# A change to a kernel

A Trainium2 kernel in raw Bass. Each change is traced through the code before it is run; then its result is given, and at the end why.

## The inputs

From the reference program:

~~~python
D_MODEL = 1024
BATCH = 1
SEQ = 1024
DEPTH = 1
ATTN_HEADS = 16
ATTN_KV_HEADS = 4
ATTN_HEAD_DIM = 64
ATTN_GROUPS = ATTN_HEADS // ATTN_KV_HEADS
ATTN_WIDTH = ATTN_HEADS * ATTN_HEAD_DIM
ATTN_KV_WIDTH = ATTN_KV_HEADS * ATTN_HEAD_DIM
WINDOW = 128
ATTN_BLOCK = 128
MLSTM_HEADS = 8
MLSTM_QK_DIM = 64
MLSTM_V_DIM = 128
MLSTM_QK_WIDTH = MLSTM_HEADS * MLSTM_QK_DIM
MLSTM_V_WIDTH = MLSTM_HEADS * MLSTM_V_DIM
MLSTM_CHUNK = 64
CONV_WIDTH = 4
FORGET_BIAS_LO = 3.0
FORGET_BIAS_HI = 6.0
M_INIT = -1e30
RMS_EPS = 1e-6
SPLIT_SIZES = (ATTN_WIDTH, ATTN_KV_WIDTH, ATTN_KV_WIDTH, ATTN_WIDTH,
               MLSTM_QK_WIDTH, MLSTM_QK_WIDTH, MLSTM_V_WIDTH, MLSTM_HEADS, MLSTM_HEADS,
               MLSTM_V_WIDTH, MLSTM_V_WIDTH, D_MODEL, D_MODEL)
SPLIT_IDX = tuple(sum(SPLIT_SIZES[:i + 1]) for i in range(len(SPLIT_SIZES) - 1))
PROJ_WIDTH = sum(SPLIT_SIZES)
F_GATE_OFFSET = sum(SPLIT_SIZES[:8])
kernel_name = 'hybrid_swa_sink_mlstm_gated_merge'
def setup_inputs(seed: int = 0) -> dict:
    key = jax.random.key(seed)
    ks = jax.random.split(key, 12)
    nrm = jax.random.normal
    x = nrm(ks[0], (BATCH, SEQ, D_MODEL), jnp.float32)
    norm_w = 1.0 + 0.02 * nrm(ks[1], (DEPTH, D_MODEL), jnp.float32)
    w_in = nrm(ks[2], (DEPTH, D_MODEL, PROJ_WIDTH), jnp.float32) * (D_MODEL ** -0.5)
    b_in = 0.01 * nrm(ks[3], (DEPTH, PROJ_WIDTH), jnp.float32)
    b_in = b_in.at[:, F_GATE_OFFSET:F_GATE_OFFSET + MLSTM_HEADS].add(
        jnp.linspace(FORGET_BIAS_LO, FORGET_BIAS_HI, MLSTM_HEADS, dtype=jnp.float32))
    attn_sinks = 0.5 * nrm(ks[4], (DEPTH, ATTN_HEADS), jnp.float32)
    conv_w = nrm(ks[5], (DEPTH, CONV_WIDTH, 2 * MLSTM_QK_WIDTH), jnp.float32) * (CONV_WIDTH ** -0.5)
    conv_b = 0.01 * nrm(ks[6], (DEPTH, 2 * MLSTM_QK_WIDTH), jnp.float32)
    mlstm_norm_w = 1.0 + 0.02 * nrm(ks[7], (DEPTH, MLSTM_V_WIDTH), jnp.float32)
    w_branch_attn = nrm(ks[8], (DEPTH, ATTN_WIDTH, D_MODEL), jnp.float32) * (ATTN_WIDTH ** -0.5)
    w_branch_mlstm = nrm(ks[9], (DEPTH, MLSTM_V_WIDTH, D_MODEL), jnp.float32) * (MLSTM_V_WIDTH ** -0.5)
    w_out = nrm(ks[10], (DEPTH, D_MODEL, D_MODEL), jnp.float32) * (D_MODEL ** -0.5)
    final_norm_w = 1.0 + 0.02 * nrm(ks[11], (D_MODEL,), jnp.float32)
    return {'x': x, 'norm_w': norm_w, 'w_in': w_in, 'b_in': b_in, 'attn_sinks': attn_sinks,
            'conv_w': conv_w, 'conv_b': conv_b, 'mlstm_norm_w': mlstm_norm_w,
            'w_branch_attn': w_branch_attn, 'w_branch_mlstm': w_branch_mlstm,
            'w_out': w_out, 'final_norm_w': final_norm_w}
def setup_inputs(seed=0):
    import zlib
    import numpy as np
    out = dict(_drawn_inputs(seed))
    spreads = {}
    factors = {'norm_w': 6.757,
     'attn_sinks': 200.0,
     'conv_b': 64.0,
     'mlstm_norm_w': 110.849,
     'final_norm_w': 22.621}
    for name, (base, spread) in spreads.items():
        noise = np.random.default_rng([zlib.crc32(name.encode()), seed]).standard_normal(out[name].shape)
        drawn = base * np.exp(spread * noise) if base else spread * noise
        out[name] = __import__('jax').numpy.asarray(drawn.astype(out[name].dtype))
    for name, factor in factors.items():
        out[name] = (out[name] * factor).astype(out[name].dtype)
    return out
~~~

## The kernel

This version passes the check below. Parts that the changes do not touch are left out, as marked.

~~~python
import concourse.bass as bass
from concourse import mybir
from contextlib import ExitStack
F32 = mybir.dt.float32
F32R = mybir.dt.float32r
BF16 = mybir.dt.bfloat16
I8 = mybir.dt.int8
ALU = mybir.AluOpType
ACT = mybir.ActivationFunctionType
AXX = mybir.AxisListType.X
ds = bass.ds
P = 128
D = 1024
T = 1024
KT = D // P
NB = T // P
HEADS, KV, HD = 16, 4, 64
GR = HEADS // KV
MH, MK, MV = 8, 64, 128
PAIRS = MH // 2
EPS = 1e-6
NEG = -1e30
BANK = 512
KB = 1024
# ... lines 25 to 27 left out
R_NORM, R_MNORM, R_CONVW, R_CONVB, ROWS = 68, 76, 84, 116, 124
STD_TILES, BA, BM, BO = 5, 5, 13, 21
GATES = 1
TERMS = 3
MMS = 2 * KT * TERMS
KH = KT // 2
PRODUCT = KH * TERMS
PAIR = 7 * PRODUCT
WPAIRS = 32
OPAIRS = NB // 2
# ... lines 38 to 48 left out
def later(i):
# ... lines 50 to 66 left out
def build(nc, x, norm_w, w_in, b_in, sinks, conv_w, conv_b, mnorm_w, wba, wbm, w_out, fnorm_w, out):
    ctx = ExitStack()
    with ctx:
        def sem(name):
            return ctx.enter_context(nc.semaphore(name))
        BASE = 16512
        H_AT = BASE
        W_AT = H_AT + 112 * KB
        EV_AT = W_AT + 34 * KB
        M_AT = EV_AT + 8 * KB
        kept = [M_AT + 43744]
        def at(name, offset, shape, dt=F32):
            return nc.alloc_sbuf_tensor_at(name, shape, dt, offset=offset)
# ... lines 80 to 100 left out
        o11, o_s2, o12, o22, o_s3, o_s1, o_s4 = [h_block(name, n) for n, name in
                                                  enumerate(("o11", "o_s2", "o12", "o22", "o_s3", "o_s1", "o_s4"))]
        def h_full(name, n, part):
            return at(name, H_AT + 16 * KB * n + 8 * KB * part, [P, KH, BANK])
# ... lines 105 to 111 stand in the diff
        w22 = at("w22", W_AT + 6 * KB, [P, KH, P])
        t1 = at("t1", W_AT + 8 * KB, [P, KH, P])
        t2 = at("t2", W_AT + 10 * KB, [P, KH, P])
# ... lines 115 to 119 left out
        ring0, ring1 = ring(0, 26), ring(1, 30)
        w_raw = [at(f"w_raw{s}", W_AT + 4 * KB * s, [P, KT, P]) for s in range(2)]
        w_hi = [at(f"w_hi{s}", W_AT + o * KB, [P, KT, P], F32R) for s, o in enumerate((16, 8, 24))]
# ... lines 123 to 132 stand in the diff
        g_f = at("g_f", M_AT + 4096, [MH, T])
        f12 = at("f12", M_AT + 8224, [P, KH, BANK])
        s4_sum = at("s4_sum", M_AT + 20512, [P, KH, BANK])
# ... lines 136 to 173 left out
        merged = at("merged", M_AT, [P, KT, T])
        o_t2 = at("o_t2", M_AT + 32768, [P, KH, P])
        x_more = at("x_more", M_AT + 35488, [P, 2, T])
# ... lines 177 to 190 left out
        sumsq = sb("sumsq", [P, 2 * NB])
# ... lines 192 to 203 left out
        pair_norm = sb("pair_norm", [P, 2])
        den = sb("den", [P, 2])
# ... lines 206 to 211 stand in the diff
        FRESH = 6
        X = [4, 5, 6, 7]
        O_BANKS = [(4, 5, 6, 7), (2, 3, 0, 1)]
# ... lines 215 to 220 left out
        scr_end = nc.dram_tensor("ends_scratch", [2, MH * NB, 1], F32).ap()
        scr_before = nc.dram_tensor("before_scratch", [MH, NB], F32).ap()
# ... lines 223 to 229 stand in the diff
        vectors_in = sem("vectors_in")
        x_in = [sem(f"x_in{t}") for t in range(NB)]
        gate_slot_clear = sem("gate_slot_clear")
        w_in_sem = [sem(f"w_landed{s}") for s in range(2)]
        w_split = sem("w_split")
        tile_done = sem("tile_done")
# ... lines 236 to 269 left out
        sum_made = sem("sum_made")
        w1_hi = sem("w1_hi")
        w2_hi = sem("w2_hi")
        w3_hi = sem("w3_hi")
        w4_hi = sem("w4_hi")
        w5_hi = sem("w5_hi")
        w6_hi = sem("w6_hi")
        w7_hi = sem("w7_hi")
        w1_ready = sem("w1_ready")
        w2_ready = sem("w2_ready")
        w3_ready = sem("w3_ready")
        w4_ready = sem("w4_ready")
        w5_ready = sem("w5_ready")
        w6_ready = sem("w6_ready")
        w7_ready = sem("w7_ready")
        p1_done = sem("p1_done")
        p2_done = sem("p2_done")
        p3_done = sem("p3_done")
        p4_done = sem("p4_done")
        p5_done = sem("p5_done")
        p6_done = sem("p6_done")
        p7_done = sem("p7_done")
        a_copied = sem("a_copied")
        b_out = sem("b_out")
        c_out = sem("c_out")
        c11_out = sem("c11_out")
        c12_out = sem("c12_out")
        c21_out = sem("c21_out")
        c22_out = sem("c22_out")
# ... lines 299 to 352 left out
        wo_sum = sem("wo_sum")
        wo_stored = sem("wo_stored")
        um_free = sem("um_free")
        wo_again = [sem(f"wo_again{n}") for n in range(3)]
        wo_hi_ready = sem("wo_hi_ready")
        wo_split = sem("wo_split")
        merged_ready = sem("merged_ready")
        merged_rest = sem("merged_rest")
        res_sumsq = sem("res_sumsq")
        res_var = sem("res_var")
        res_root = sem("res_root")
        y_ready = sem("y_ready")
        y_out = [sem(f"y_out{s}") for s in range(2)]
        passed = sem("passed")
        sp_passed = sem("sp_passed")
# ... lines 368 to 375 stand in the diff
            return q_T[:, j, token_half(h)]
        def z_dest(j, h):
# ... lines 378 to 383 stand in the diff
            return mz[:, j, token_half(h)]
        def ua_part(k):
# ... lines 386 to 397 left out
        block = ctx.enter_context(nc.Block())
# ... lines 399 to 401 left out
        x_rows = x.rearrange("(t p) d -> p t d", p=P)
        wo_rows = w_out.rearrange("(k p) n -> p k n", p=P)
        out_rows = out.rearrange("(t p) d -> p t d", p=P)
        @block.sync
        def _(sp):
            for t in range(4):
                sp.dma_start(xs[:, t, :], x_rows[:, t, :]).then_inc(x_in[t], 16)
            for row, src in ((R_Q, b_in[0:MI0]), (R_O, b_in[MO0:GM0 + D]), (R_NORM, norm_w),
                             (R_MNORM, mnorm_w), (R_CONVB, conv_b)):
                rows = src.shape[0] // P
# ... lines 412 to 520 left out
            sp.wait_ge(p3_done, WPAIRS)
            u_block(2, scr_m, UM_f[:, 2, 1], um_in)
            def weights(t0, tiles):
                cols = [c if isinstance(c, int) else sp.snap(c) for _, _, c in tiles]
                need = [n if isinstance(n, int) else sp.snap(n) for n in (t0 + j - 1 for j, _, _ in tiles)]
                for (j, src, _), c, n in zip(tiles, cols, need):
                    sp.wait_ge(w_split, n)
                    sp.sem_inc(sp_passed, 1)
                    s = slot(BA + j)
                    sp.dma_start(w_raw[s][:], src[:, :, ds(c, P)]).then_inc(w_in_sem[s], 16)
# ... lines 531 to 533 left out
            def output_weights():
                sp.wait_ge(tile_done, BM)
# ... lines 536 to 574 stand in the diff
            sp.wait_ge(v_out, 16 * 2)
            sp.wait_ge(ga_out, 16 * KV)
            sp.wait_ge(gm_out, 16 * PAIRS)
        @block.gpsimd
        def _(pool):
# ... lines 580 to 664 left out
            for j in range(2):
                s = slot(BA + j)
                pool.wait_ge(first_w_hi, j + 1)
                if j == 0:
                    pool.wait_ge(p2_done, WPAIRS)
                if j == 1:
                    pool.wait_ge(ua_ready, KT)
                nc.gpsimd.tensor_tensor(flat(w_lo[s][:]), flat(w_raw[s][:]), flat(w_hi[s][:]).bitcast(F32), ALU.subtract)\
                    .then_inc(w_split, 1)
            def split_tiles(i):
                for j in range(2):
                    s, t = slot(BA + j), BA + 2 * i + j
                    pool.wait_ge(w_in_sem[s], landed(BA + j) + 16 * i)
                    pool.wait_ge(tile_done, t - 1)
                    split(flat(w_raw[s][:]), flat(w_hi[s][:]), flat(w_lo[s][:]))
            with pool.Fori(1, KT) as i:
# ... lines 681 to 717 stand in the diff
            def dense(t, s, lo, hi, gate=None, halves=False):
                for m in range(lo, hi):
# ... lines 720 to 730 left out
                if hi == MMS:
                    mm.then_inc(tile_done, 1)
# ... lines 733 to 786 left out
            def turn_attention_v(n):
                pe.wait_ge(tile_out, 4 + n)
                for c in range(NB):
                    mm = nc.tensor.transpose(ps[:, X[2 * n + c // 4], (c % 4) * P:(c % 4 + 1) * P],
                                             ev[:, n, c * P:(c + 1) * P], ident[:])
# ... lines 792 to 799 stand in the diff
                    mm = nc.tensor.matmul(ps[:, bank, :], w[:, k, :], h[:, k, :], start=(m == 0), stop=(m == PRODUCT - 1))
                return mm
            def product_1(i, lo, hi):
                if lo == 0:
                    pe.wait_ge(w1_ready, i + 1)
# ... lines 805 to 808 left out
            def product_6(i, lo, hi):
                if lo == 0:
                    pe.wait_ge(w6_ready, i + 1)
# ... lines 812 to 1005 left out
            def branch_a_step(i):
                if not later(i):
                    pe.wait_ge(c22_out, WPAIRS)
                branch(BA + 2 * i, 1, ua_part, None if later(i) else ua_landed)
                if not later(i):
                    pe.wait_ge(c12_out, WPAIRS)
# ... lines 1012 to 1015 left out
                branch(BM + 1 + 2 * i, 0, um_part, None, final(i, KT // 2))
            ended(pe, KT // 2, branch_m_step)
# ... lines 1018 to 1062 stand in the diff
        @block.scalar
        def _(act):
            A = nc.scalar.activation
            def squares_of(t):
                act.wait_ge(x_in[t], 16)
                act.drain()
                A(ev[:, 0, :], xs[:, t, :], ACT.Square, accum_out=sumsq[:, t:t + 1]).then_inc(x_sumsq, 1)
# ... lines 1070 to 1072 left out
            def high_parts(half):
                for k in range(KT):
                    act.wait_ge(x_turned, KT * half + k + 1)
                    A(H[half][k // KH][0][:, k % KH, :], ps[:, BANKS[half][k], :], ACT.Copy,
                      scale=par[:, R_NORM + k:R_NORM + k + 1]).then_inc(hT_hi_ready, 1)
# ... lines 1078 to 1303 left out
            def mlstm_step(p):
# ... lines 1305 to 1409 left out
                def sum_squares(c):
                    act.drain()
                    act.wait_ge(m_den, 8 * p + c + 1)
                    for j in range(2):
                        if j:
                            act.drain()
                        ins = A(junk[:], v1[:, c, j, 0:MV], ACT.Square, scale=den_inv[:, c, j:j + 1],
                                accum_out=sumsq[:, 2 * c + j:2 * c + j + 1])
                    return ins
                for c in range(NB):
# ... lines 1420 to 1426 left out
                    if c:
                        act.wait_ge(m_state, 8 * p + c)
                        for j in range(2):
                            ins = A(inter[:, j, :], ps[:, X[3], j * (MV + 1):(j + 1) * (MV + 1)], ACT.Copy,
                                    scale=tok_gate[:, c, 1, j:j + 1])
# ... lines 1432 to 1460 left out
            def gate_tanh_of(j, n):
                act.wait_ge(gate_in[j], 16 * n)
                A(ev[:, j, :], ev[:, j, :], ACT.Tanh, scale=0.5).then_inc(gate_tanh, 1)
            act.wait_ge(gm_out, 16 * PAIRS)
            def branch_a_step(i):
# ... lines 1466 to 1472 left out
                if not final(i, KT // 2):
                    for j in range(2):
                        A(UM[:, ds(i, 1), 0, j, :], UM_f[:, ds(i, 1), 1, j, :], ACT.Copy).then_inc(um_hi, 1)
                else:
                    act.wait_ge(mu_ready, PAIRS)
# ... lines 1478 to 1488 stand in the diff
                    act.wait_ge(tile_out, BM - 1 + n)
                else:
                    act.wait_ge(merged_ready, n - 1)
# ... lines 1492 to 1588 stand in the diff
            def variance(t):
                dve.wait_ge(x_sumsq, t + 1)
                V.tensor_scalar(rstd[:, t:t + 1], sumsq[:, t:t + 1], 1.0 / D, EPS, ALU.mult, ALU.add).then_inc(x_var, 1)
# ... lines 1592 to 1594 left out
            def normalised(t):
                inverse_root(t)
                dve.drain()
                V.tensor_scalar(xs[:, t, :], xs[:, t, :], rstd[:, t:t + 1], None, ALU.mult).then_inc(x_norm, 1)
            def low_parts(half):
                for k in range(KT):
                    hi, lo = H[half][k // KH]
                    dve.wait_ge(hT_hi_ready, KT * half + k + 1)
                    V.scalar_tensor_tensor(lo[:, k % KH, :], ps[:, BANKS[half][k], :], par[:, R_NORM + k:R_NORM + k + 1],
                                           hi[:, k % KH, :].bitcast(F32), ALU.mult, ALU.subtract).then_inc(hT_lo_ready, 1)
# ... lines 1605 to 1984 left out
            def branch_a_step(i):
                for j in range(2):
# ... lines 1987 to 1993 left out
                    V.tensor_tensor(lo, full, hi.bitcast(F32), ALU.subtract).then_inc(um_ready, 1)
                    dve.wait_ge(gate_tanh, n + 1)
                    dve.wait_ge(tile_done, BA + 1 + n)
# ... lines 1997 to 2005 stand in the diff
                if n == 2:
                    dve.wait_ge(wo_in, 16 * 4)
                    V.tensor_tensor(f_s1[:], f_o21[:], f_o22[:], ALU.add).then_inc(wo_sum, 1)
# ... lines 2009 to 2024 stand in the diff
                    ins = V.scalar_tensor_tensor(ev[:, j, part], ev[:, j, part], 1.0, dense_ps(BM + j)[:, part],
                                                 ALU.add, ALU.mult)
# ... lines 2027 to 2030 left out
                if last:
                    gated(slice(0, 2 * P)).then_inc(merged_ready, 1)
                else:
# ... lines 2034 to 2058 stand in the diff
                V.tensor_tensor(r, sumsq[:, 2 * j:2 * j + 1], sumsq[:, 2 * j + 1:2 * j + 2], ALU.add)
                dve.drain()
                V.tensor_scalar(r, r, 1.0 / D, EPS, ALU.mult, ALU.add).then_inc(res_var, 1)
# ... lines 2062 to 2122 stand in the diff
    import concourse.bacc as bacc
    from concourse.bass_utils import run_bass_kernel_spmd
    ins = {"x": x[0], "norm_w": norm_w[0], "w_in": w_in[0], "b_in": b_in[0], "attn_sinks": attn_sinks[0],
# ... lines 2126 to 2138 left out
~~~

## The check

Each version is built for the chip and then run in the instruction-level simulator with its race detector on. The run must end, and the outputs must be finite and agree with the reference within bounds. A version can fail by a data race, a semaphore race, a deadlock, NaN or inf, wrong values, a read of memory that it has not written, or a refusal by the build. The simulator fills memory that was never written with NaN and refuses most reads of bytes that still belong to an earlier tile. The race detector takes semaphore waits and drains, with what follows from them, as order. Queue order serves between TensorE's matmuls and transposes, except in the row-tile case below; on another engine it does not order a compute instruction's write after an earlier compute instruction's read, whatever the distance. It also counts as data races, when nothing orders them, two engines on one PSUM bank and 32-partition quadrant, reads included; two matmuls from different row tiles of one tiling mode into one bank and quadrant; and two Pool instructions in which different Q7 cores both read or both write the same 16 partitions, the cores being counted from each operand's start partition. A wait on an engine's compute instruction covers its earlier compute instructions. Most reads of SBUF or PSUM bytes last written under another tensor's name are refused, padding included.

## Change 1, to the kernel above

~~~diff
--- before.py
+++ after.py
@@ -105,7 +105,9 @@
         f_o11, f_o12, f_o22 = h_full("f_o11", 0, 1), h_full("f_o12", 2, 1), h_full("f_o22", 3, 1)
         f_o21, f_s1, f_s3 = h_full("f_o21", 1, 1), h_full("f_s1", 1, 0), h_full("f_s3", 1, 1)
         f_s2, f_s4 = h_full("f_s2", 1, 1), h_full("f_s4", 1, 0)
-        f_again = [h_full(f"f_again{n}", n, 1) for n in (4, 5, 6)]
+        s3_hi = at("s3_hi", H_AT + 32 * KB, [P, KH, BANK], F32R)
+        s3_lo = at("s3_lo", H_AT + 24 * KB, [P, KH, BANK], F32R)
+        f_again = [h_full(f"f_again{n}", n, 1) for n in (5, 6)]
         w11 = at("w11", W_AT, [P, KH, P])
         w21 = at("w21", W_AT + 2 * KB, [P, KH, P])
         w12 = at("w12", W_AT + 4 * KB, [P, KH, P])
@@ -123,10 +125,12 @@
         w_lo = [at(f"w_lo{s}", W_AT + (o + 4) * KB, [P, KT, P], F32R) for s, o in enumerate((16, 8, 24))]
         um_hi67 = at("um_hi67", W_AT + 26 * KB, [P, 2, T], F32R)
         o_ring = [(at(f"o_ring{n}_hi", W_AT + o * KB, [P, KH, P], F32R),
-                   at(f"o_ring{n}_lo", W_AT + (o + 2) * KB, [P, KH, P], F32R)) for n, o in enumerate((8, 12, 16, 20, 26))]
+                   at(f"o_ring{n}_lo", W_AT + (o + 2) * KB, [P, KH, P], F32R)) for n, o in enumerate((8, 12, 4, 26, 30))]
         o_t1 = at("o_t1", W_AT + 24 * KB, [P, KH, P])
-        o_t3 = at("o_t3", W_AT + 30 * KB, [P, KH, P])
-        o_t4 = at("o_t4", W_AT + 32 * KB, [P, KH, P])
+        o_t3 = at("o_t3", W_AT, [P, KH, P])
+        o_t4 = at("o_t4", W_AT + 2 * KB, [P, KH, P])
+        fnw = at("fnw", W_AT + 16 * KB, [P, T])
+        squares = at("squares", W_AT + 20 * KB, [P, BANK])
         ev = at("ev", EV_AT, [P, 2, T])
         xs = at("xs", M_AT, [P, NB, T])
         g_i = at("g_i", M_AT, [MH, T])
@@ -206,6 +210,7 @@
         den_inv = sb("den_inv", [P, NB, 2])
         gate_T = sb("gate_T", [P, 4, MH, NB])
         c_in_order = at("c_in_order", kept[0], [P, T])
+        x_early = at("x_early", kept[0], [P, T])
         c_split = sb("c_split", [P, T], F32R)
         ps = ctx.enter_context(nc.psum_tensor("ps", [P, 8, BANK], F32))
         BANKS = [[0, 2, 4, 5, 6, 7, 1, 3], [4, 5, 1, 3, 6, 7, 4, 5]]
@@ -223,7 +228,8 @@
         scr_decay = nc.dram_tensor("decay_scratch", [MH * NB, 1], F32).ap()
         scr_u = nc.dram_tensor("u_scratch", [KT, P, T], F32).ap()
         scr_m = nc.dram_tensor("m_scratch", [KT, P, T], F32).ap()
-        scr_s = nc.dram_tensor("s_scratch", [3, P, KH, BANK], F32).ap()
+        scr_s = nc.dram_tensor("s_scratch", [2, P, KH, BANK], F32).ap()
+        scr_split = nc.dram_tensor("s_split_scratch", [2, P, KH, BANK], F32).ap()
         scr_a = nc.dram_tensor("ga_scratch", [KT, P, T], F32).ap()
         scr_g = nc.dram_tensor("gm_scratch", [KT, P, T], F32).ap()
         params_in = sem("params_in")
@@ -368,8 +374,6 @@
         def merged_part(half, o, j):
             n = 2 * o + j
             return merged[:, KH * half:KH * half + KH, n * P:(n + 1) * P]
-        fnw = w_raw[0][:].rearrange("p k n -> p (k n)")
-        squares = w_raw[1][:].rearrange("p k n -> p (k n)")
         def token_half(h):
             return slice(h * BANK, (h + 1) * BANK)
         def q_part(j, h):
@@ -378,6 +382,19 @@
             return silu_z[:, j, token_half(h)]
         def ev_part(j, h):
             return ev[:, j, token_half(h)]
+        def y_part(o, j, h, half=True):
+            part = slice(2 * h, 2 * h + 2) if half else slice(0, 4)
+            if o == 0:
+                return ev[:, j, :].rearrange("p (a n) -> p a n", a=4)[:, part, :]
+            return merged[:, 4 * j + part.start:4 * j + part.stop, 2 * P * (o - 1):2 * P * o]
+        def x_part(o, j, h):
+            rows = x_more[:, j, :] if o else x_early[:] if j else ev[:, 0, :]
+            return rows.rearrange("p (a n) -> p a n", a=4)[:, 2 * h:2 * h + 2, :]
+        def out_part(t, h, half):
+            rows = out_rows[:, t, :].rearrange("p (a n) -> p a n", a=4)
+            return rows[:, 2 * h:2 * h + 2, :] if half else rows
+        def o_bank(bank):
+            return ps[:, bank, :].rearrange("p (a n) -> p a n", a=2)
         def raw_part(j, h):
             return raw[:, j, 3 + h * BANK:3 + (h + 1) * BANK]
         def mz_dest(j, h):
@@ -536,39 +553,46 @@
                 for half, dst in ((0, f_o11), (0, f_o21), (1, f_o22), (1, f_o12)):
                     first = BANK if dst in (f_o21, f_o22) else 0
                     sp.dma_start(dst[:], wo_rows[:, KH * half:KH * half + KH, first:first + BANK]).then_inc(wo_in, 16)
-            def keep_sum(n, made, f):
-                sp.wait_ge(wo_sum, made)
-                sp.dma_start(scr_s[n], f[:]).then_inc(wo_stored, 16)
             for i in range(KT // 2):
                 weights(BM + 2 * i, [(0, wbm_cols, 2 * P * i), (1, wbm_cols, P + 2 * P * i)])
                 if i == 0:
                     output_weights()
-                if i == 1:
-                    keep_sum(1, 1, f_s1)
-                    keep_sum(0, 2, f_s3)
                 if i == 2:
-                    keep_sum(2, 4, f_s4)
-            sp.wait_ge(w_split, BO)
-            sp.dma_start(fnw, fnorm_w.partition_broadcast(P)).then_inc(vectors_in, 16)
-            sp.wait_ge(wo_stored, 16 * 3)
-            for n in range(3):
-                sp.wait_ge(um_free, n + 1)
-                sp.dma_start(f_again[n][:], scr_s[n]).then_inc(wo_again[n], 16)
+                    sp.wait_ge(wo_sum, 1)
+                    sp.dma_start(scr_s[0], f_s1[:]).then_inc(wo_stored, 16)
+                    sp.wait_ge(wo_hi_ready, 1)
+                    sp.dma_start(scr_split[0], s3_hi[:].bitcast(F32)).then_inc(wo_stored, 16)
+                    sp.wait_ge(wo_sum, 3)
+                    sp.dma_start(scr_split[1], s3_lo[:].bitcast(F32)).then_inc(wo_stored, 16)
+            sp.wait_ge(wo_sum, 5)
+            sp.dma_start(scr_s[1], f_s4[:]).then_inc(wo_stored, 16)
+            sp.dma_start(x_early[:], x_rows[:, 1, :]).then_inc(x_in[1], 16)
+            sp.wait_ge(merged_ready, KT - 1)
+            sp.dma_start(ev[:, 0, :], x_rows[:, 0, :]).then_inc(x_in[0], 16)
+            sp.wait_ge(wo_stored, 16 * 4)
+            sp.wait_ge(um_free, 1)
+            for part in range(2):
+                sp.dma_start(o_s3[part][:].bitcast(F32), scr_split[part]).then_inc(wo_again[0], 16)
+            for n in range(2):
+                sp.wait_ge(um_free, n + 2)
+                sp.dma_start(f_again[n][:], scr_s[n]).then_inc(wo_again[n + 1], 16)
             sp.wait_ge(tile_done, BO)
             for j in range(2):
-                sp.dma_start(x_more[:, j, :], x_rows[:, j, :]).then_inc(x_in[j], 16)
+                sp.dma_start(x_more[:, j, :], x_rows[:, 2 + j, :]).then_inc(x_in[2 + j], 16)
+            sp.dma_start(fnw[:], fnorm_w.partition_broadcast(P)).then_inc(vectors_in, 16)
             for o in range(OPAIRS):
                 last = o == OPAIRS - 1
+                if o and not last:
+                    for j in range(2):
+                        sp.wait_ge((c21_out, c22_out)[j], WPAIRS + o + 1)
+                        sp.dma_start(x_more[:, j, :], x_rows[:, 2 * o + j + 2, :]).then_inc(x_in[2 * o + j + 2], 16)
                 for j in range(2):
-                    if not last:
-                        sp.wait_ge((c21_out, c12_out)[j], WPAIRS + o + 1)
-                        sp.dma_start(x_more[:, j, :], x_rows[:, 2 * o + j + 2, :]).then_inc(x_in[j], 16)
                     sp.wait_ge(y_ready, 2 * o + j + 1)
-                    part = slice(0, BANK) if last and j == 1 else slice(0, D)
-                    sp.dma_start(out_rows[:, 2 * o + j, part], ev[:, j, part]).then_inc(y_out[j], 16)
+                    half = last and j == 1
+                    sp.dma_start(out_part(2 * o + j, 0, half), y_part(o, j, 0, half)).then_inc(y_out[j], 16)
                 if last:
                     sp.wait_ge(y_ready, NB + 1)
-                    sp.dma_start(out_rows[:, NB - 1, BANK:D], ev[:, 1, BANK:D]).then_inc(y_out[1], 16)
+                    sp.dma_start(out_part(NB - 1, 1, True), y_part(o, 1, 1, True)).then_inc(y_out[1], 16)
             for s in range(2):
                 sp.wait_ge(y_out[s], 16 * (NB // 2 + s))
                 sp.wait_ge(k_out[s], 16)
@@ -681,37 +705,42 @@
                 split_tiles(i)
             def sub(dst, a, b):
                 return nc.gpsimd.tensor_tensor(dst, a, b, ALU.subtract)
-            for o in range(OPAIRS):
+            def o_sum(dst, half_a, a, half_b, b, o, part):
+                right = merged_part(half_b, o, b) if half_b is not None else b
+                return sub(dst[:, part, :], merged_part(half_a, o, a)[:, part, :], right[:, part, :])
+            every, early, late = slice(0, KH), slice(0, KH - 1), slice(KH - 1, KH)
+            pool.wait_ge(merged_ready, KH)
+            o_sum(o_t1, 0, 1, 0, 0, 0, every).then_inc(sum_made, 1)
+            pool.wait_ge(w1_hi, WPAIRS + 1)
+            sub(o_ring[0][1][:], merged_part(0, 0, 0), o_ring[0][0][:].bitcast(F32)).then_inc(w1_ready, 1)
+            pool.wait_ge(merged_ready, KT - 1)
+            pool.drain()
+            o_sum(o_t2, 1, 1, None, o_t1, 0, early)
+            o_sum(o_t3, 1, 1, 0, 1, 0, early)
+            pool.drain()
+            o_sum(o_t4, 1, 0, None, o_t2, 0, early)
+            pool.wait_ge(merged_ready, KT)
+            o_sum(o_t2, 1, 1, None, o_t1, 0, late).then_inc(sum_made, 1)
+            o_sum(o_t3, 1, 1, 0, 1, 0, late).then_inc(sum_made, 1)
+            pool.drain()
+            o_sum(o_t4, 1, 0, None, o_t2, 0, late).then_inc(sum_made, 1)
+            pool.wait_ge(w6_hi, WPAIRS + 1)
+            sub(o_ring[1][1][:], o_t2[:], o_ring[1][0][:].bitcast(F32)).then_inc(w6_ready, 1)
+            pool.wait_ge(merged_rest, 1)
+            for o in range(1, OPAIRS):
                 i = WPAIRS + o
-                w11_o, w12_o = merged_part(0, o, 0), merged_part(0, o, 1)
-                w21_o, w22_o = merged_part(1, o, 0), merged_part(1, o, 1)
-                pool.wait_ge(merged_ready, KH)
-                if o:
-                    pool.wait_ge(merged_rest, 1)
-                    pool.wait_ge(w5_ready, i)
-                sub(o_t1[:], w12_o, w11_o).then_inc(sum_made, 1)
-                if o:
-                    pool.drain()
-                    sub(o_t2[:], w22_o, o_t1[:]).then_inc(sum_made, 1)
-                pool.wait_ge(w1_hi, i + 1)
-                sub(o_ring[0][1][:], w11_o, o_ring[0][0][:].bitcast(F32)).then_inc(w1_ready, 1)
-                if o == 0:
-                    pool.wait_ge(merged_ready, KT)
-                    pool.drain()
-                    sub(o_t2[:], w22_o, o_t1[:]).then_inc(sum_made, 1)
+                pool.wait_ge(w7_ready, i)
+                o_sum(o_t3, 1, 1, 0, 1, o, every).then_inc(sum_made, 1)
+                pool.wait_ge(w5_ready, i)
+                o_sum(o_t1, 0, 1, 0, 0, o, every).then_inc(sum_made, 1)
+                pool.drain()
+                pool.wait_ge(w6_ready, i)
+                o_sum(o_t2, 1, 1, None, o_t1, o, every).then_inc(sum_made, 1)
+                pool.drain()
+                pool.wait_ge(w4_ready, i)
+                o_sum(o_t4, 1, 0, None, o_t2, o, every).then_inc(sum_made, 1)
                 pool.wait_ge(w6_hi, i + 1)
                 sub(o_ring[1][1][:], o_t2[:], o_ring[1][0][:].bitcast(F32)).then_inc(w6_ready, 1)
-                if o:
-                    pool.wait_ge(w7_ready, i)
-                else:
-                    pool.wait_ge(tile_done, BO)
-                sub(o_t3[:], w22_o, w12_o).then_inc(sum_made, 1)
-                if o:
-                    pool.wait_ge(w4_ready, i)
-                sub(o_t4[:], w21_o, o_t2[:]).then_inc(sum_made, 1)
-                if o == 0:
-                    pool.wait_ge(w3_hi, i + 1)
-                    sub(o_ring[4][1][:], w22_o, o_ring[4][0][:].bitcast(F32)).then_inc(w3_ready, 1)
         @block.tensor
         def _(pe):
             W_SLOT = (0, 1, 2, 1, 0)
@@ -792,8 +821,10 @@
                 mm.then_inc(v_turned, 1)
             pe.wait_ge(s1_made, 1)
             turn_attention_v(0)
-            def terms(bank, weights, tokens, lo, hi):
+            def terms(bank, weights, tokens, lo, hi, late=None):
                 for m in range(lo, hi):
+                    if late is not None and m == PRODUCT - TERMS:
+                        late()
                     k, term = divmod(m, TERMS)
                     w = weights[(0, 0, 1)[term]]
                     h = tokens[(0, 1, 0)[term]]
@@ -1018,45 +1049,40 @@
             def output_pair(o):
                 i = WPAIRS + o
                 bank_a, bank_b, bank_c, bank_d = O_BANKS[o % 2]
-                def output_2():
-                    pe.wait_ge(w2_ready, i + 1)
-                    if o >= 2:
-                        pe.wait_ge(c12_out, i - 1)
-                    terms(bank_c, o_ring[2], o12, 0, PRODUCT).then_inc(p2_done, 1)
+                def w2_rest():
+                    pe.wait_ge(w2_ready, i + 2)
                 pe.wait_ge(w1_ready, i + 1)
                 if o == 0:
                     pe.wait_ge(wo_split, 4)
                 if o == 1:
                     pe.wait_ge(tile_out, BO)
                 if o >= 2:
-                    pe.wait_ge(c21_out, i - 1)
+                    pe.wait_ge(c12_out, i - 1)
                 terms(bank_a, o_ring[0], o11, 0, PRODUCT).then_inc(p1_done, 1)
                 if o == 0:
-                    output_2()
+                    pe.wait_ge(w2_ready, i + 1)
+                    terms(bank_c, o_ring[2], o12, 0, PRODUCT, late=w2_rest).then_inc(p2_done, 1)
                 pe.wait_ge(w6_ready, i + 1)
-                if o >= 2:
-                    pe.wait_ge(c22_out, i - 1)
                 terms(bank_b, o_ring[1], o_s2, 0, PRODUCT).then_inc(p6_done, 1)
                 if o:
-                    output_2()
-                pe.wait_ge(w7_ready, i + 1)
-                if o >= 2:
-                    pe.wait_ge(c_out, i - 1)
-                if o == 0:
-                    pe.wait_ge(wo_split, 5)
-                terms(bank_d, o_ring[3], o_s3, 0, PRODUCT).then_inc(p7_done, 1)
+                    pe.wait_ge(w2_ready, i + 2)
+                    terms(bank_c, o_ring[2], o12, 0, PRODUCT).then_inc(p2_done, 1)
                 pe.wait_ge(w4_ready, i + 1)
                 pe.wait_ge(a_copied, i + 1)
                 terms(bank_a, o_ring[0], o22, 0, PRODUCT).then_inc(p4_done, 1)
+                pe.wait_ge(w7_ready, i + 1)
+                if o == 0:
+                    pe.wait_ge(wo_again[0], 16 * 2)
+                terms(bank_d, o_ring[3], o_s3, 0, PRODUCT).then_inc(p7_done, 1)
                 pe.wait_ge(w5_ready, i + 1)
                 pe.wait_ge(b_out, i + 1)
                 if o == 0:
-                    pe.wait_ge(wo_split, 6)
+                    pe.wait_ge(wo_split, 5)
                 terms(bank_b, o_ring[1], o_s1, 0, PRODUCT).then_inc(p5_done, 1)
                 pe.wait_ge(w3_ready, i + 1)
                 pe.wait_ge(c11_out, i + 1)
                 if o == 0:
-                    pe.wait_ge(wo_split, 7)
+                    pe.wait_ge(wo_split, 6)
                 terms(bank_c, o_ring[4], o_s4, 0, PRODUCT).then_inc(p3_done, 1)
             for o in range(OPAIRS):
                 output_pair(o)
@@ -1478,11 +1504,8 @@
                     for j in range(2):
                         A(um_hi67[:, j, :], mz[:, j, :], ACT.Copy).then_inc(um_hi, 1)
             ended(act, KT // 2, branch_a_step)
-            def output_high(n, made, block, f):
-                act.wait_ge(wo_sum, made)
-                if n == 3:
-                    act.wait_ge(wo_stored, 16 * 3)
-                A(block[0][:], f[:], ACT.Copy).then_inc(wo_hi_ready, 1)
+            def output_high(hi, f):
+                A(hi[:], f[:], ACT.Copy).then_inc(wo_hi_ready, 1)
             for n in range(KT):
                 i, j = divmod(n, 2)
                 if n < 2:
@@ -1492,97 +1515,115 @@
                 gate_row(j, scr_g, n)
                 if n >= 1:
                     gate_tanh_of((n - 1) % 2, KT // 2 + (n - 1) // 2 + 1)
-                if n == 5:
-                    output_high(0, 3, o11, f_o11)
-                    output_high(1, 4, o12, f_o12)
+                if n == 3:
+                    act.wait_ge(wo_sum, 2)
+                    output_high(s3_hi, f_s3)
+                if n == 4:
+                    output_high(o11[0], f_o11)
+                    output_high(o22[0], f_o22)
                 if n == 6:
-                    output_high(2, 4, o22, f_o22)
-                    output_high(3, 4, o_s2, f_s2)
+                    act.wait_ge(wo_stored, 16 * 3)
+                    output_high(o12[0], f_o12)
             gate_tanh_of(1, KT)
+            act.wait_ge(wo_stored, 16 * 4)
+            output_high(o_s2[0], f_s2)
             def o_high(n, src):
                 return A(o_ring[n][0][:], src, ACT.Copy)
+            def sums_made(o, first_pair, later):
+                act.wait_ge(sum_made, 4 * (WPAIRS + o) + (later if o else first_pair))
             def o_high_1(o):
                 if o == 0:
+                    act.wait_ge(merged_ready, KH)
                     act.wait_ge(tile_done, BO - 1)
                 else:
+                    act.wait_ge(merged_rest, 1)
                     act.wait_ge(p4_done, WPAIRS + o)
                 o_high(0, merged_part(0, o, 0)).then_inc(w1_hi, 1)
-            def o_high_6(o):
-                act.wait_ge(sum_made, 4 * (WPAIRS + o) + 2)
-                if o:
-                    act.wait_ge(p5_done, WPAIRS + o)
-                o_high(1, o_t2[:]).then_inc(w6_hi, 1)
             def o_high_2(o):
-                if o:
-                    act.wait_ge(p2_done, WPAIRS + o)
-                else:
-                    act.wait_ge(merged_ready, KT)
-                    act.wait_ge(tile_done, BO)
+                act.wait_ge(merged_rest, 1)
+                act.wait_ge(p2_done, WPAIRS + o)
                 o_high(2, merged_part(1, o, 0)).then_inc(w2_hi, 1)
-            def o_high_7(o):
-                act.wait_ge(sum_made, 4 * (WPAIRS + o) + 3)
-                if o:
-                    act.wait_ge(p7_done, WPAIRS + o)
-                o_high(3, o_t3[:]).then_inc(w7_hi, 1)
+            def first_high_2(part):
+                A(o_ring[2][0][:, part, :], merged_part(1, 0, 0)[:, part, :], ACT.Copy).then_inc(w2_hi, 1)
             def o_high_3(o):
                 if o:
                     act.wait_ge(p3_done, WPAIRS + o)
                 o_high(4, merged_part(1, o, 1)).then_inc(w3_hi, 1)
             def o_high_4(o):
-                act.wait_ge(sum_made, 4 * (WPAIRS + o) + 4)
+                sums_made(o, 4, 4)
                 act.wait_ge(p1_done, WPAIRS + o + 1)
                 o_high(0, o_t4[:]).then_inc(w4_hi, 1)
             def o_high_5(o):
+                sums_made(o, 1, 2)
                 act.wait_ge(p6_done, WPAIRS + o + 1)
                 o_high(1, o_t1[:]).then_inc(w5_hi, 1)
+            def o_high_6(o):
+                sums_made(o, 2, 3)
+                if o:
+                    act.wait_ge(p5_done, WPAIRS + o)
+                o_high(1, o_t2[:]).then_inc(w6_hi, 1)
+            def o_high_7(o):
+                sums_made(o, 3, 1)
+                if o:
+                    act.wait_ge(p7_done, WPAIRS + o)
+                else:
+                    act.wait_ge(tile_done, BO)
+                o_high(3, o_t3[:]).then_inc(w7_hi, 1)
             def again_high(n, block):
-                act.wait_ge(wo_again[n], 16)
+                act.wait_ge(wo_again[n + 1], 16)
                 A(block[0][:], f_again[n][:], ACT.Copy).then_inc(wo_hi_ready, 1)
-            def square(o, n, j, half):
-                part = token_half(half)
-                act.wait_ge((c11_out, c21_out, c22_out, c12_out)[n], WPAIRS + o + 1)
-                A(squares[:, part], ev[:, j, part], ACT.Square, accum_out=sumsq[:, 2 * j + half:2 * j + half + 1])\
-                    .then_inc(res_sumsq, 1)
+            def square(o, done, j, half):
+                act.wait_ge(done, WPAIRS + o + 1)
+                n = 2 * j + half
+                A(squares[:].rearrange("p (a n) -> p a n", a=2), y_part(o, j, half), ACT.Square,
+                  accum_out=sumsq[:, n:n + 1]).then_inc(res_sumsq, 1)
             def res_root_of(o, j):
                 act.wait_ge(res_var, 2 * o + j + 1)
                 A(rstd[:, j:j + 1], rstd[:, j:j + 1], ACT.Sqrt).then_inc(res_root, 1)
-            act.wait_ge(merged_ready, KH)
             o_high_1(0)
-            o_high_2(0)
+            act.wait_ge(merged_ready, KT - 1)
+            act.wait_ge(w_split, BO - 1)
+            first_high_2(slice(0, KH - 1))
+            act.wait_ge(merged_ready, KT)
+            first_high_2(slice(KH - 1, KH))
             o_high_6(0)
             for o in range(OPAIRS):
                 last = o == OPAIRS - 1
                 act.wait_ge(p1_done, WPAIRS + o + 1)
+                if o == 0:
+                    act.wait_ge(merged_rest, 1)
+                A(y_part(o, 1, 0), o_bank(O_BANKS[o % 2][0]), ACT.Copy, scale=0.5).then_inc(a_copied, 1)
+                o_high_4(o)
                 if o:
-                    act.wait_ge(y_out[0], 16 * o)
-                A(ev[:, 0, 0:BANK], ps[:, O_BANKS[o % 2][0], :], ACT.Copy, scale=0.5).then_inc(a_copied, 1)
-                if o == 0:
-                    again_high(0, o_s3)
+                    res_root_of(o - 1, 1)
+                else:
                     o_high_7(0)
-                    again_high(1, o_s1)
-                o_high_4(o)
+                    o_high_3(0)
+                    again_high(0, o_s1)
                 o_high_5(o)
                 if o == 0:
-                    o_high_3(0)
-                    again_high(2, o_s4)
+                    again_high(1, o_s4)
+                    o_high_1(1)
                 if not last:
-                    act.wait_ge(merged_rest, 1)
                     o_high_2(o + 1)
-                square(o, 0, 0, 0)
+                if o:
+                    act.wait_ge(res_sumsq, 4 * o)
+                square(o, c11_out, 0, 0)
+                if o and not last:
+                    o_high_1(o + 1)
                 if not last:
-                    o_high_1(o + 1)
-                square(o, 1, 0, 1)
+                    o_high_7(o + 1)
+                act.wait_ge(res_sumsq, 4 * o + 1)
+                square(o, c21_out, 0, 1)
+                res_root_of(o, 0)
                 if not last:
                     o_high_6(o + 1)
-                act.wait_ge(res_sumsq, 4 * o + 2)
-                square(o, 2, 1, 1)
-                res_root_of(o, 0)
-                if not last:
-                    o_high_7(o + 1)
-                square(o, 3, 1, 0)
-                res_root_of(o, 1)
+                square(o, c22_out, 1, 1)
                 if not last:
                     o_high_3(o + 1)
+                act.wait_ge(res_sumsq, 4 * o + 3)
+                square(o, c12_out, 1, 0)
+            res_root_of(OPAIRS - 1, 1)
         @block.vector
         def _(dve):
             V = nc.vector
@@ -1997,9 +2038,12 @@
                     V.scalar_tensor_tensor(merged[:, ds(n, 1), :].rearrange("p a n -> p (a n)"), ev[:, j, :], 1.0,
                                            dense_ps(BA + j), ALU.add, ALU.mult).then_inc(tile_out, 1)
             ended(dve, KT // 2, branch_a_step)
-            def output_low(n, block, f):
+            def output_low(n, lo, hi, f):
                 dve.wait_ge(wo_hi_ready, n)
-                V.tensor_tensor(block[1][:], f[:], block[0][:].bitcast(F32), ALU.subtract).then_inc(wo_split, 1)
+                return V.tensor_tensor(lo[:], f[:], hi[:].bitcast(F32), ALU.subtract)
+            def first_low_2(part):
+                V.tensor_tensor(o_ring[2][1][:, part, :], merged_part(1, 0, 0)[:, part, :],
+                                o_ring[2][0][:, part, :].bitcast(F32), ALU.subtract).then_inc(w2_ready, 1)
             for n in range(KT):
                 i, j = divmod(n, 2)
                 last = n == KT - 1
@@ -2009,16 +2053,20 @@
                     dve.drain()
                     V.tensor_tensor(f_s3[:], f_o11[:], f_o21[:], ALU.subtract).then_inc(wo_sum, 1)
                 if n == 4:
-                    dve.wait_ge(wo_stored, 16 * 2)
+                    output_low(1, s3_lo, s3_hi, f_s3).then_inc(wo_sum, 1)
+                if n == 5:
+                    dve.wait_ge(wo_stored, 16 * 3)
                     V.tensor_tensor(f_s2[:], f_s1[:], f_o11[:], ALU.subtract).then_inc(wo_sum, 1)
                     dve.drain()
                     V.tensor_tensor(f_s4[:], f_o12[:], f_s2[:], ALU.subtract).then_inc(wo_sum, 1)
                 if n == 6:
-                    output_low(1, o11, f_o11)
-                    output_low(2, o12, f_o12)
-                if n == 7:
-                    output_low(3, o22, f_o22)
-                    output_low(4, o_s2, f_s2)
+                    output_low(2, o11[1], o11[0], f_o11).then_inc(wo_split, 1)
+                    output_low(3, o22[1], o22[0], f_o22).then_inc(wo_split, 1)
+                if last:
+                    output_low(4, o12[1], o12[0], f_o12).then_inc(wo_split, 1)
+                    output_low(5, o_s2[1], o_s2[0], f_s2).then_inc(wo_split, 1)
+                    dve.wait_ge(w2_hi, WPAIRS + 1)
+                    first_low_2(slice(0, KH - 1))
                 dve.wait_ge(gate_tanh, KT + n + 1)
                 dve.wait_ge(tile_done, BM + 1 + n)
                 def gated(part):
@@ -2034,25 +2082,26 @@
                     gated(slice(0, T)).then_inc(merged_ready, 1)
             def o_low(n, src):
                 return V.tensor_tensor(o_ring[n][1][:], src, o_ring[n][0][:].bitcast(F32), ALU.subtract)
+            def o_low_1(o):
+                dve.wait_ge(w1_hi, WPAIRS + o + 1)
+                o_low(0, merged_part(0, o, 0)).then_inc(w1_ready, 1)
             def o_low_2(o):
-                dve.wait_ge(w2_hi, WPAIRS + o + 1)
+                dve.wait_ge(w2_hi, WPAIRS + o + 2)
                 o_low(2, merged_part(1, o, 0)).then_inc(w2_ready, 1)
-            def o_low_7(o):
-                dve.wait_ge(w7_hi, WPAIRS + o + 1)
-                o_low(3, o_t3[:]).then_inc(w7_ready, 1)
+            def o_low_3(o):
+                dve.wait_ge(w3_hi, WPAIRS + o + 1)
+                o_low(4, merged_part(1, o, 1)).then_inc(w3_ready, 1)
             def o_low_4(o):
                 dve.wait_ge(w4_hi, WPAIRS + o + 1)
                 o_low(0, o_t4[:]).then_inc(w4_ready, 1)
             def o_low_5(o):
                 dve.wait_ge(w5_hi, WPAIRS + o + 1)
                 o_low(1, o_t1[:]).then_inc(w5_ready, 1)
-            def o_low_3(o):
-                dve.wait_ge(w3_hi, WPAIRS + o + 1)
-                o_low(4, merged_part(1, o, 1)).then_inc(w3_ready, 1)
+            def o_low_7(o):
+                dve.wait_ge(w7_hi, WPAIRS + o + 1)
+                o_low(3, o_t3[:]).then_inc(w7_ready, 1)
             def half_of(bank, dst, src):
-                return V.scalar_tensor_tensor(dst, ps[:, bank, :], 0.5, src, ALU.mult, ALU.add)
-            def x_part(j, h):
-                return x_more[:, j, token_half(h)]
+                return V.scalar_tensor_tensor(dst, o_bank(bank), 0.5, src, ALU.mult, ALU.add)
             def scaled(o, j):
                 r = rstd[:, j:j + 1]
                 dve.wait_ge(res_sumsq, 4 * o + 2 * j + 2)
@@ -2062,61 +2111,69 @@
                 dve.wait_ge(res_root, 2 * o + j + 1)
                 V.reciprocal(r, r)
                 dve.drain()
-                for part in (slice(0, BANK), slice(BANK, D)) if o == OPAIRS - 1 and j == 1 else (slice(0, D),):
-                    V.scalar_tensor_tensor(ev[:, j, part], ev[:, j, part], r, fnw[:, part], ALU.mult, ALU.mult)\
-                        .then_inc(y_ready, 1)
-            dve.wait_ge(vectors_in, 16 * 4)
-            o_low_2(0)
+                halves = o == OPAIRS - 1 and j == 1
+                for h in range(2 if halves else 1):
+                    y = y_part(o, j, h, halves)
+                    w = fnw[:].rearrange("p (a n) -> p a n", a=4)
+                    w = w[:, 2 * h:2 * h + 2, :] if halves else w
+                    V.scalar_tensor_tensor(y, y, r, w, ALU.mult, ALU.mult).then_inc(y_ready, 1)
+            dve.wait_ge(w2_hi, WPAIRS + 2)
+            first_low_2(slice(KH - 1, KH))
             gated(slice(2 * P, T)).then_inc(merged_rest, 1)
-            output_low(5, o_s3, f_again[0])
-            o_low_7(0)
             dve.drain()
             for o in range(OPAIRS):
                 i = WPAIRS + o
                 bank_a, bank_b, bank_c, bank_d = O_BANKS[o % 2]
                 last = o == OPAIRS - 1
-                if o:
-                    o_low_4(o)
+                c11, c21, c12, c22 = y_part(o, 0, 0), y_part(o, 0, 1), y_part(o, 1, 0), y_part(o, 1, 1)
+                dve.wait_ge(x_in[2 * o], 16 * 2)
                 dve.wait_ge(a_copied, i + 1)
+                half_of(bank_a, c11, x_part(o, 0, 0))
+                o_low_4(o)
+                if o == 0:
+                    o_low_7(0)
+                    o_low_3(0)
+                else:
+                    scaled(o - 1, 1)
                 dve.wait_ge(p6_done, i + 1)
-                if o:
-                    dve.wait_ge(y_out[1], 16 * o)
-                half_of(bank_b, ev_part(1, 0), ev_part(0, 0)).then_inc(b_out, 1)
+                half_of(bank_b, c12, c12).then_inc(b_out, 1)
                 if o == 0:
-                    o_low_4(0)
-                    output_low(6, o_s1, f_again[1])
+                    output_low(6, o_s1[1], o_s1[0], f_again[0]).then_inc(wo_split, 1)
                 o_low_5(o)
-                dve.wait_ge(x_in[0], 16 * (o + 2))
-                V.tensor_tensor(ev_part(0, 0), ev_part(0, 0), x_part(0, 0), ALU.add)
-                dve.drain()
                 dve.wait_ge(p2_done, i + 1)
-                half_of(bank_c, ev_part(0, 0), ev_part(0, 0)).then_inc(c11_out, 1)
+                half_of(bank_c, c11, c11).then_inc(c11_out, 1)
                 if o == 0:
-                    output_low(7, o_s4, f_again[2])
-                dve.wait_ge(p7_done, i + 1)
-                half_of(bank_d, ev_part(1, 1), ev_part(1, 0)).then_inc(c_out, 1)
-                dve.drain()
-                V.tensor_tensor(x_part(0, 1), x_part(0, 1), ev_part(1, 1), ALU.add)
-                dve.wait_ge(x_in[1], 16 * (o + 2))
-                V.tensor_tensor(ev_part(1, 1), ev_part(1, 1), x_part(1, 1), ALU.add)
-                dve.drain()
-                dve.wait_ge(p4_done, i + 1)
-                half_of(bank_a, ev_part(0, 1), x_part(0, 1)).then_inc(c21_out, 1)
-                dve.wait_ge(p5_done, i + 1)
-                half_of(bank_b, ev_part(1, 0), ev_part(1, 0))
-                half_of(bank_b, ev_part(1, 1), ev_part(1, 1)).then_inc(c22_out, 1)
-                dve.drain()
-                V.tensor_tensor(ev_part(1, 0), ev_part(1, 0), x_part(1, 0), ALU.add)
+                    output_low(7, o_s4[1], o_s4[0], f_again[1]).then_inc(wo_split, 1)
+                    o_low_1(1)
                 if not last:
                     o_low_2(o + 1)
+                dve.wait_ge(p4_done, i + 1)
+                half_of(bank_a, c21, x_part(o, 0, 1))
+                if o and not last:
+                    o_low_1(o + 1)
+                dve.drain()
+                dve.wait_ge(p7_done, i + 1)
+                half_of(bank_d, c22, c12)
+                dve.drain()
+                V.tensor_tensor(c21, c21, c22, ALU.add).then_inc(c21_out, 1)
+                dve.drain()
+                dve.wait_ge(x_in[2 * o + 1], 16 * 2)
+                V.tensor_tensor(c22, c22, x_part(o, 1, 1), ALU.add)
+                V.tensor_tensor(c12, c12, x_part(o, 1, 0), ALU.add)
+                if not last:
+                    o_low_7(o + 1)
+                dve.drain()
+                dve.wait_ge(p5_done, i + 1)
+                half_of(bank_b, c22, c22).then_inc(c22_out, 1)
+                half_of(bank_b, c12, c12)
+                if o == 0:
+                    dve.wait_ge(vectors_in, 16 * 4)
                 scaled(o, 0)
                 dve.wait_ge(p3_done, i + 1)
-                half_of(bank_c, ev_part(1, 0), ev_part(1, 0)).then_inc(c12_out, 1)
-                if not last:
-                    o_low_7(o + 1)
-                scaled(o, 1)
+                half_of(bank_c, c12, c12).then_inc(c12_out, 1)
                 if not last:
                     o_low_3(o + 1)
+            scaled(OPAIRS - 1, 1)
 def kernel(x, norm_w, w_in, b_in, attn_sinks, conv_w, conv_b, mlstm_norm_w, w_branch_attn, w_branch_mlstm,
            w_out, final_norm_w):
     import numpy as np
~~~

### Trace

1. The hunks in order.
 - Handles: `s3_hi` at H+32 KB, `s3_lo` at H+24 KB, `f_again` for blocks 5 and 6.
 - W area: `o_ring` at 8, 12, 4, 26, 30; `o_t3` at 0, `o_t4` at 2, `fnw` at 16, `squares` at 20. `x_early` shares `kept[0]`.
 - DRAM: `scr_s` shrinks, `scr_split` is new.
 - Helpers: `y_part`, `x_part`, `out_part`, `o_bank`.
 - SP: stores, reloads, x rows and output stores.
 - Pool: sums in new order, pair 0 split into early and late.
 - PE: `late` in `terms`, output order p1, p2, p6, p4, p7, p5, p3 in pair 0 (p6 before p2 in later pairs), bank waits reduced to `c12_out`.
 - ACT and DVE: splits, rings, residual, squares and scaling reordered.

2. W map in KB: t3 0-2, t4 2-4, ring2 4-8, ring0 8-12, ring1 12-16, `fnw` 16-20, `squares` 20-22, t1 24-26, ring3 26-30, ring4 30-34. These are disjoint and end at the 34 KB limit.

3. Do old weights still live there? `slot` is left out. `o_high_1(0)` fills 8-10, which is `w_hi[1]`, after `tile_done` 20, so tile 19 should hold slot 1 and tile 20 slot 0.
 - Ring2 covers `w_raw[1]`; ACT waits `w_split, BO - 1` = 20, the split of tile 19.
 - t3 and t4 cover `w_raw[0]`. Pool splits tile 20 itself, then runs `pool.drain()` before writing them.
 - Rings 3 and 4 cover `um_hi67`; `o_high_7(0)` waits `tile_done, BO` and `o_high_3(0)` follows it.
 - `fnw` is loaded after `tile_done, BO`. Closed on the printed waits.

4. w_out sums. `wo_sum`: f_s1 1, f_s3 2, s3_lo 3, f_s2 4, f_s4 5. At n=3 ACT makes `s3_hi` after 2. At n=4 DVE subtracts into `s3_lo`, the bytes of `f_s3`, elementwise in place. SP stores f_s1, s3_hi and s3_lo after 1, `wo_hi_ready` 1 and 3.
 - f_s2 overwrites 24 KB and o12 hi overwrites 32 KB, each after `wo_stored` 48, the full sum of three stores. f_s4 overwrites f_s1 after the same wait and a drain.
 - o_s2 hi overwrites f_s4 after 64.

5. Does `output_low(2)` at n=6 overwrite `f_o11` too soon? Its last DVE read, the f_s2 sum, stands before a drain. `output_low(4)` overwrites `f_o12`, read by f_s4 at n=5. DVE at n=6 waits `gate_tanh` 15, which ACT gives in its iteration 7 after `merged_ready` 6, raised by gated(5) behind f_s4. Ordered.
 - `wo_hi_ready` is s3, o11, o22, o12, o_s2, s1, s4 = 1 to 7, matching `output_low`. `wo_split` reaches 4, then 5, then 6, as PE waits.

6. Can SP's i=2 block hang? `wo_sum` 3 needs DVE at n=4, hence tile BM+3, loaded at i=1. ACT at n=4 does tanh of row 3 before its own copies. DVE at n=5 needs the three stores, already issuable. No cycle.

7. o_s3 reload: both parts wait `um_free` 1 and `wo_stored` 64, and PE waits `wo_again[0]` 32. The lines raising `um_free` are left out; no printed line shows one part freed before the other. The bytes are written through `o_s3` itself with `bitcast(F32)`, from values already rounded, with no cast on HWDGE.

8. Split ring 2. `first_high_2` gives `w2_hi` 33 and 34, the DVE lows give `w2_ready` 33 and 34. `terms` calls `late` at m=9, where k=3, waiting 34. Pair 1 waits 35 on both semaphores. The early part reads merged rows 4 to 6, ready at 7. DVE waits 33 inside its last gate iteration; ACT reaches it with merged_ready 7, tile_done 20 and wo_stored 64, none needing gated(7).

9. Pool. Pair 0 `sum_made`: t1 129, t2 130, t3 131, t4 132; waits 4, 1, 2, 3 fit. Later pairs: t3, t1, t2, t4 = 1 to 4; waits 1, 2, 3, 4 fit. Drains separate t1 to t2 to t4. For o=1, t3 waits w7_ready 33, t1 w5_ready 33 (which follows p6 and so Pool's w6_ready, covering its read of t1), t2 w6_ready 33, t4 w4_ready 33.
 - `w1_ready` comes from Pool at 33, then DVE at 34, the latter behind p4_done 33, which follows PE's wait for 33. Increments are ordered.

10. PSUM. DVE reads bank_a for c11 only after `a_copied`. PE's p4 overwrites it after `w4_ready`, raised behind that read. p5 waits `b_out`, p3 waits `c11_out`. At o=2, `c12_out` 33 marks the last bank read of pair 0, covering all four banks of DVE; o=3 waits 34.

11. Does y overwrite live merged data? At o=1 y takes columns 0 to 255, those of pair 0. ACT writes after p1_done 34, hence w1_ready 34, which follows DVE's `o_low_3(0)` and therefore ACT's `o_high_3(0)`; PE's earlier w6_ready 33 covers Pool. At o=3 the columns are 512 to 767 with the same chain, and pair 3's 768 onward remain untouched.

12. Residual rows. `ev[:,0,:]` is loaded after merged_ready 7, when row 6's gating is over; ACT writes `ev[:,1]` after `merged_rest`. `x_more` takes rows 2,3, then 4,5 after c21_out and c22_out 34, then 6,7 after 35; each follows its reads. `x_in[t]` stands at 32 each time. `x_early` shares bytes with `c_in_order` and `c_split`, whose uses are left out.

13. In pair 0, c11 is written from bank_a and read again for bank_c with no drain. Is that stale? `o_low_4`, `o_low_7`, `o_low_3` and the bank_b operation stand between. "VectorE: DVE Perf Modes" in the Trainium skill measures one intervening DVE operation as enough for a read after write. For o of 1 or more, `scaled(o - 1, 1)` brings drains. The first operation also reads those bytes before the second writes them; its own write of them lies in between. This stays the thinnest place.

14. Algebra: c12 = A/2+B/2; c22 = that + D/2; c21 = A'/2 + x + c22 before x is added to c22; then B'/2 and C'/2. This is the former result.

15. Squares: waits on 4o, 4o+1, the root chain for 4o+2, and 4o+3 order the shared `squares`. At o=1 ACT does `res_root_of(0, 1)` after `o_high_4(1)`, while DVE has passed `o_low_4(1)` and raises res_var 2. `y_ready` runs to 8 and 9, y_out to 64 and 80.

16. Counts, addresses and chains agree, and no cycle appears. The riskiest new access is y over `merged`, closed by w1_ready behind `o_low_3`; the residual doubts are the undrained c11 of pair 0 and the hidden `um_free` lines. The forecast is a pass.

Verdict before the run: it passes the check (chance of passing: 73 in 100).

### Result

The version failed with a data race.

~~~text
RaceCondition: Single-core race (core 0)
READ(ev_137) without proper synchronization with prior op WRITE(ev_137) which is DVE instruction #1147, but this READ is only synchronized with DVE instructions through #1146.
Prior Instruction I-9820 : DVE TensorScalarPtr wait:S[a_copied]>=33 out=[dt.float32@ev_137_set:[[2048, 128], [1, 512]]] in=[dt.float32@ps_set+2048:[[4096, 128], [1, 512]], 0.5, dt.float32@ev_137_set:[[2048, 128], [1, 512]]] op0=AluOpType.mult reverse0=False op1=AluOpType.add reverse1=False apply_transpose=False is_tensor_scalar_addr=False is_scalar_tensor_tensor=True is_tensor_tensor_scan=False negate_second_output=False 
Current Instruction I-9834 : DVE TensorScalarPtr wait:S[p2_done]>=33 out=[dt.float32@ev_137_set:[[2048, 128], [1, 512]]] in=[dt.float32@ps_set+3072:[[4096, 128], [1, 512]], 0.5, dt.float32@ev_137_set:[[2048, 128], [1, 512]]] op0=AluOpType.mult reverse0=False op1=AluOpType.add reverse1=False apply_transpose=False is_tensor_scalar_addr=False is_scalar_tensor_tensor=True is_tensor_tensor_scan=False negate_second_output=False  update:S[c11_out]++1
~~~

## Trying a fix

Step 13 names it: #1147, I-9820, writes `c11` after `a_copied` 33, and I-9834 reads it after `p2_done` 33. Intervening operations give the detector no order. Pair 0 alone lacks the drains of `scaled`; a drain there supplies it. Other in-place chains have drains or waits that order them.

~~~diff
--- before.py
+++ after.py
@@ -2140,4 +2140,5 @@
                 if o == 0:
                     output_low(6, o_s1[1], o_s1[0], f_again[0]).then_inc(wo_split, 1)
+                    dve.drain()
                 o_low_5(o)
                 dve.wait_ge(p2_done, i + 1)
~~~

The drain stands after the bank_a write of `c11` and before its bank_c read in pair 0, so both the read and the rewrite are ordered. Later pairs already pass through `scaled`. It moves no semaphore count or address and waits on no other engine, so it cannot close a cycle. The remaining risk is a fault further on that this race hid, mainly `um_free` and the shared `x_early` bytes, whose lines are left out. Chance of passing: 80 in 100.

The patched version passed the check.

The passing run confirms that the missing order on `c11` in pair 0 was this version's only fault under the check; the patched version was not run on a chip. The `dve.drain()` cures it and keeps the rest of the change. It also holds `o_low_5(0)` behind the earlier VectorE work, so that overlap is given up. Directly before `dve.wait_ge(p2_done, i + 1)` the drain would order the same pair.

## Why change 1 failed

The rule is the check's own: on VectorE only waits and drains give order, and queue order does not. A wait helps only if its signal depends on something VectorE issues at or after the write. `w4_ready` does, but it feeds p4, and VectorE waits for `p4_done` only after the bank_c operation. Before the change ScalarE wrote this half, VectorE then added x to it in place, and a `dve.drain()` stood between that addition and the bank_c operation.

On a chip harm is unlikely (not run): the skill page on VectorE perf modes measures that one intervening DVE operation removes the stale read, and six intervene here.

The trace in hindsight. Step 13 went wrong. It found the exact pair, "c11 is written from bank_a and read again for bank_c with no drain", then closed it with "one intervening DVE operation as enough for a read after write". That is a measurement of the chip; the forecast concerned a detector that accepts only waits and drains here. Following each VectorE wait between the write and the bank_c operation of pair 0 back to its signaller would have shown no printed signal that depends on the `c11` write or on anything VectorE issues after it.

The step's remark that the first operation's own write lies between its read and the later write is no order either, for the same reason.

Step 16 kept this as a residual doubt but ranked it below a pass, although the order is missing on every schedule.

To carry over. When a reordering makes an instruction read or write what an earlier one of the same engine wrote, or write what it read, look for a drain, or a wait whose signal depends on a compute instruction or a drain that engine issues at or after the earlier access, in the first trip as well as the later ones; only between TensorE instructions, except across row tiles, does queue order serve. Intervening operations may protect the chip, but they do not satisfy this race detector.
